# Keeping TensorE busy with zero matmuls in the modulation and attention phases, moving two weight low-part splits to GpSimd, and reordering the final dense tail on VectorE

A Trainium2 kernel in raw Bass, reviewed for correctness before it was run.

## The reference

~~~python
import jax
import jax.numpy as jnp
from jax import lax
import numpy as np
D_MODEL = 1024
BATCH = 1
SEQ = 1024
DEPTH = 1
MIX_WIDTH = D_MODEL
GLA_WIDTH = MIX_WIDTH // 2
POOL_WIDTH = MIX_WIDTH - GLA_WIDTH
GLA_HEADS = 4
GLA_DV = GLA_WIDTH // GLA_HEADS
GLA_DK = GLA_DV // 2
GLA_KEY_WIDTH = GLA_HEADS * GLA_DK
GLA_GATE_RANK = 16
GLA_TAU = 16.0
GLA_CHUNK = 64
POOL_WINDOWS = (2, 4, 8, 16)
POOL_GROUPS = len(POOL_WINDOWS)
POOL_GROUP_WIDTH = POOL_WIDTH // POOL_GROUPS
PEER_HEADS = 8
PEER_NKEYS = 128
PEER_EXPERTS = PEER_NKEYS * PEER_NKEYS
PEER_QDIM = 256
PEER_HALF = PEER_QDIM // 2
PEER_TOPK = 16
PEER_TOKEN_BLOCK = 128
N_MOD = 6
EPS = 1e-6
IN_SIZES = (GLA_KEY_WIDTH, GLA_KEY_WIDTH, GLA_WIDTH, GLA_WIDTH, GLA_GATE_RANK, GLA_GATE_RANK, POOL_WIDTH)
IN_COLS = sum(IN_SIZES)
IN_SPLITS = tuple(int(s) for s in np.cumsum(IN_SIZES)[:-1])
kernel_name = "hybrid_gla_pool_peer_encoder_layer"
def rmsnorm(x, g):
    xf = x.astype(jnp.float32)
    y = xf * lax.rsqrt(jnp.mean(xf * xf, axis=-1, keepdims=True) + EPS)
    return (y * g.astype(jnp.float32)).astype(x.dtype)
def gla_chunked(q, k, v, log_a, strict):
    B, H, S, dk = q.shape
    dv = v.shape[-1]
    C = GLA_CHUNK
    n = S // C
    qc = q.reshape(B, H, n, C, dk).astype(jnp.float32)
    kc = k.reshape(B, H, n, C, dk).astype(jnp.float32)
    vc = v.reshape(B, H, n, C, dv).astype(jnp.float32)
    b = jnp.cumsum(log_a.reshape(B, H, n, C, dk), axis=3)
    b_last = b[:, :, :, -1:, :]
    q_dec = qc * jnp.exp(b)
    k_inv = kc * jnp.exp(-b)
    k_end = kc * jnp.exp(b_last - b)
    scores = jnp.einsum('bhnid,bhnjd->bhnij', q_dec, k_inv)
    mask = jnp.tril(jnp.ones((C, C), dtype=bool), k=-1 if strict else 0)
    scores = jnp.where(mask, scores, 0.0)
    o_intra = jnp.einsum('bhnij,bhnjv->bhniv', scores, vc)
    u = jnp.einsum('bhnjd,bhnjv->bhndv', k_end, vc)
    gamma = jnp.exp(b_last[:, :, :, 0, :])
    def step(state, inp):
        g_n, u_n = inp
        return g_n[..., None] * state + u_n, state
    init = jnp.zeros((B, H, dk, dv), jnp.float32)
    _, s_prev = lax.scan(step, init, (jnp.moveaxis(gamma, 2, 0), jnp.moveaxis(u, 2, 0)))
    s_prev = jnp.moveaxis(s_prev, 0, 2)
    o_inter = jnp.einsum('bhnid,bhndv->bhniv', q_dec, s_prev)
    return (o_intra + o_inter).reshape(B, H, S, dv)
def gla_group(q, k, v, r, af, ab, w_af, b_af, w_ab, b_ab, g_head):
    B, S, _ = q.shape
    def heads(t, d):
        return t.reshape(B, S, GLA_HEADS, d).transpose(0, 2, 1, 3)
    qh = heads(q, GLA_DK) * (GLA_DK ** -0.5)
    kh = heads(k, GLA_DK)
    vh = heads(v, GLA_DV)
    log_af = jax.nn.log_sigmoid((af @ w_af + b_af).astype(jnp.float32)) / GLA_TAU
    log_ab = jax.nn.log_sigmoid((ab @ w_ab + b_ab).astype(jnp.float32)) / GLA_TAU
    o_f = gla_chunked(qh, kh, vh, heads(log_af, GLA_DK), strict=False)
    o_b = jnp.flip(gla_chunked(jnp.flip(qh, 2), jnp.flip(kh, 2), jnp.flip(vh, 2),
                               jnp.flip(heads(log_ab, GLA_DK), 2), strict=True), 2)
    o = jnp.transpose(o_f + o_b, (0, 2, 1, 3)).astype(q.dtype)
    o = rmsnorm(o, g_head.reshape(GLA_HEADS, GLA_DV)).reshape(B, S, GLA_WIDTH)
    return o * jax.nn.silu(r)
def pool_group(p, w_pool, pool_scale):
    B, S, W = p.shape
    pf = p.astype(jnp.float32)
    cs = jnp.concatenate([jnp.zeros((B, 1, W), jnp.float32), jnp.cumsum(pf, axis=1)], axis=1)
    pos = jnp.arange(S)
    outs = []
    for gi, w in enumerate(POOL_WINDOWS):
        sl = slice(gi * POOL_GROUP_WIDTH, (gi + 1) * POOL_GROUP_WIDTH)
        lo = jnp.clip(pos - w // 2, 0, S)
        hi = jnp.clip(pos + w // 2, 0, S)
        seg = cs[:, :, sl]
        total = seg[:, hi] - seg[:, lo]
        count = (hi - lo).astype(jnp.float32)[None, :, None]
        outs.append(total / count - pf[:, :, sl])
    pooled = jnp.stack(outs, axis=2).astype(p.dtype)
    y = jnp.einsum('bsgc,gcd->bsgd', pooled, w_pool)
    return y.reshape(B, S, POOL_WIDTH) * pool_scale
def peer_ffn(h, w_q, sub_keys, u_tab, v_tab):
    B, S, D = h.shape
    T = B * S
    K = PEER_TOPK
    ht = h.reshape(T, D)
    q = (ht @ w_q).reshape(T, PEER_HEADS, 2, PEER_HALF)
    s = jnp.einsum('thpd,hpnd->thpn', q, sub_keys).astype(jnp.float32)
    vals, idx = lax.top_k(s, K)
    cand = vals[:, :, 0, :, None] + vals[:, :, 1, None, :]
    top_s, top_pos = lax.top_k(cand.reshape(T, PEER_HEADS, K * K), K)
    i1 = jnp.take_along_axis(idx[:, :, 0], top_pos // K, axis=-1)
    i2 = jnp.take_along_axis(idx[:, :, 1], top_pos % K, axis=-1)
    experts = (i1 * PEER_NKEYS + i2).reshape(T, PEER_HEADS * K)
    gates = jax.nn.softmax(top_s, axis=-1).reshape(T, PEER_HEADS * K)
    nb = T // PEER_TOKEN_BLOCK
    def block(args):
        xb, eb, gb = args
        a = jax.nn.gelu(jnp.einsum('td,ted->te', xb, u_tab[eb]), approximate=False)
        coeff = (gb * a.astype(jnp.float32)).astype(xb.dtype)
        return jnp.einsum('te,ted->td', coeff, v_tab[eb])
    y = lax.map(block, (ht.reshape(nb, PEER_TOKEN_BLOCK, D),
                        experts.reshape(nb, PEER_TOKEN_BLOCK, PEER_HEADS * K),
                        gates.reshape(nb, PEER_TOKEN_BLOCK, PEER_HEADS * K)))
    return y.reshape(B, S, D)
def setup_inputs(seed: int = 0) -> dict:
    key = jax.random.key(seed)
    ks = jax.random.split(key, 24)
    L, D = DEPTH, D_MODEL
    f32 = jnp.float32
    def nrm(k, shape, scale):
        return jax.random.normal(k, shape, f32) * scale
    def gain(k, shape):
        return 1.0 + 0.01 * jax.random.normal(k, shape, f32)
    return {
        "x": jax.random.normal(ks[0], (BATCH, SEQ, D), f32),
        "c": jax.random.normal(ks[1], (BATCH, D), f32),
        "w_mod": nrm(ks[2], (L, D, N_MOD * D), 0.5 * D ** -0.5),
        "b_mod": nrm(ks[3], (L, N_MOD * D), 0.01),
        "g_pre_mix": gain(ks[4], (L, D)),
        "g_post_mix": gain(ks[5], (L, D)),
        "w_in": nrm(ks[6], (L, D, IN_COLS), D ** -0.5),
        "w_alpha_f": nrm(ks[7], (L, GLA_GATE_RANK, GLA_KEY_WIDTH), GLA_GATE_RANK ** -0.5),
        "b_alpha_f": nrm(ks[8], (L, GLA_KEY_WIDTH), 0.01),
        "w_alpha_b": nrm(ks[9], (L, GLA_GATE_RANK, GLA_KEY_WIDTH), GLA_GATE_RANK ** -0.5),
        "b_alpha_b": nrm(ks[10], (L, GLA_KEY_WIDTH), 0.01),
        "g_gla_head": gain(ks[11], (L, GLA_WIDTH)),
        "w_pool": nrm(ks[12], (L, POOL_GROUPS, POOL_GROUP_WIDTH, POOL_GROUP_WIDTH), POOL_GROUP_WIDTH ** -0.5),
        "pool_scale": gain(ks[13], (L, POOL_WIDTH)),
        "w_out": nrm(ks[14], (L, MIX_WIDTH, D), MIX_WIDTH ** -0.5),
        "g_pre_ffn": gain(ks[15], (L, D)),
        "g_post_ffn": gain(ks[16], (L, D)),
        "w_peer_q": nrm(ks[17], (L, D, PEER_HEADS * PEER_QDIM), D ** -0.5),
        "peer_sub_keys": nrm(ks[18], (L, PEER_HEADS, 2, PEER_NKEYS, PEER_HALF), PEER_HALF ** -0.5),
        "peer_u": nrm(ks[19], (L, PEER_EXPERTS, D), D ** -0.5),
        "peer_v": nrm(ks[20], (L, PEER_EXPERTS, D), PEER_HEADS ** -0.5),
    }
def reference(x, c, w_mod, b_mod, g_pre_mix, g_post_mix, w_in, w_alpha_f, b_alpha_f, w_alpha_b, b_alpha_b,
              g_gla_head, w_pool, pool_scale, w_out, g_pre_ffn, g_post_ffn, w_peer_q, peer_sub_keys,
              peer_u, peer_v):
    cond = jax.nn.silu(c)
    for l in range(DEPTH):
        mod = cond @ w_mod[l] + b_mod[l]
        sh1, sc1, gt1, sh2, sc2, gt2 = [m[:, None, :] for m in jnp.split(mod, N_MOD, axis=-1)]
        h = rmsnorm(x, g_pre_mix[l]) * (1 + sc1) + sh1
        z = h @ w_in[l]
        q, k, v, r, af, ab, p = jnp.split(z, IN_SPLITS, axis=-1)
        o_gla = gla_group(q, k, v, r, af, ab, w_alpha_f[l], b_alpha_f[l], w_alpha_b[l], b_alpha_b[l],
                          g_gla_head[l])
        o_pool = pool_group(p, w_pool[l], pool_scale[l])
        mix = jnp.concatenate([o_gla.astype(x.dtype), o_pool.astype(x.dtype)], axis=-1) @ w_out[l]
        x = x + gt1 * rmsnorm(mix, g_post_mix[l])
        h2 = rmsnorm(x, g_pre_ffn[l]) * (1 + sc2) + sh2
        y = peer_ffn(h2, w_peer_q[l], peer_sub_keys[l], peer_u[l], peer_v[l])
        x = x + gt2 * rmsnorm(y, g_post_ffn[l])
    return x
_drawn_inputs = setup_inputs
def setup_inputs(seed=0):
    import zlib
    import numpy as np
    out = dict(_drawn_inputs(seed))
    spreads = {}
    factors = {'g_pre_mix': 2.835,
     'g_post_mix': 3.119,
     'b_alpha_f': 7.443,
     'b_alpha_b': 6.528,
     'g_gla_head': 4.303,
     'pool_scale': 3.539,
     'g_post_ffn': 8.0}
    for name, (base, spread) in spreads.items():
        noise = np.random.default_rng([zlib.crc32(name.encode()), seed]).standard_normal(out[name].shape)
        drawn = base * np.exp(spread * noise) if base else spread * noise
        out[name] = jnp.asarray(drawn.astype(out[name].dtype))
    for name, factor in factors.items():
        out[name] = (out[name] * factor).astype(out[name].dtype)
    return out
~~~

## The kernel before

This version passed the check below.

Parts that the change does not touch are left out, as marked.

~~~python
from contextlib import ExitStack
import numpy as np
import concourse.bass as bass
from concourse import mybir
F32 = mybir.dt.float32
F32R = mybir.dt.float32r
U32 = mybir.dt.uint32
ALU = mybir.AluOpType
ACT = mybir.ActivationFunctionType
AX = mybir.AxisListType.X
P = 128
D = 1024
S = 1024
KC = D // P
TT = S // P
HALF = 512
N_MOD = 6
EPS = 1e-6
GLA_HEADS, GLA_DK, GLA_DV = 4, 64, 128
PAIRS = GLA_HEADS // 2
CHUNK = 64
NCHUNK = S // CHUNK
TAU = 16.0
RANK = 16
WINDOWS = (2, 4, 8, 16)
PAD = WINDOWS[-1] // 2
HEADS, NKEYS, TOPK = 8, 128, 16
QTILES = 2 * HEADS
LOWEST = -3.0e38
N = NKEYS
CHOSEN = HEADS * TOPK
CAND = TOPK + (TOPK - 1) * TOPK // 2
EARLY = 3
GATHERED = 4
LATE = TT - EARLY
DENSE = TT - GATHERED
DTOK = DENSE * P
HEAD_TILES = EARLY
STAGES = 4
RAWS, SPLITS, GELUS, ACTS, ROWS = 4, 3, 3, 4, 7
TURN = 8
ROUND = 6
TOPK_STAGES = 13
PAIRS_OF_HEADS = HEADS // 2
TOPK_ORDER = (1, 2, 3, 4, 0)
TOPK_TILES = TT - HEAD_TILES
HEADS_STAGES = ((0, 1), (2, 3), (4, 5, 6), (7, 8, 9), (10, 11), (12,))
HEADS_LAST = len(HEADS_STAGES)
STEP_STAGES = ((0, 1), (2,), (3,), (4, 5), (6, 7), (8, 9), (10,), (11,), (12,))
PAIR_STEPS = len(STEP_STAGES)
SOFTMAX_AT = PAIRS_OF_HEADS * PAIR_STEPS
TOPK_FROM, TOPK_PERIOD = 7, 40
BATCH = 8
GTOK = 2 * BATCH
GROUP = 8
GATE_BATCHES = P // BATCH
GATE_STEPS = GATE_BATCHES + 1
GATES_FROM, GATES_EVERY = 46, 3
GATES_BEFORE = lambda m: len([s for s in range(DENSE * GATE_STEPS) if s % GATE_STEPS and GATES_FROM + GATES_EVERY * s < m])
EARLY_BATCHES, EARLY_BLOCKS = GATES_BEFORE(N + 2), (GATES_BEFORE(N) + 1) // 2
DENSE_FROM = GATES_FROM + GATES_EVERY * (DENSE * GATE_STEPS - 1) + 3
DENSE_ORDER = (2, 3, 0, 1)
GATE_PIECES = 2
POOL_ADDS = 2
ROWS_FROM, PICKS, BEATS = 133, 4, 4
ROW_EVERY = (5 / 12, 7 / 12)
PICKS_FROM, PICKS_AHEAD = N + 0.75, 12
LEAD = (1.5, 2.5)
VECS = [("b_mod", N_MOD * KC), ("g_pre_mix", KC), ("g_post_mix", KC), ("b_alpha_f", PAIRS),
        ("b_alpha_b", PAIRS), ("g_gla_head", GLA_HEADS), ("pool_scale", 4), ("g_pre_ffn", KC), ("g_post_ffn", KC)]
VCOL = {}
for _name, _n in VECS:
    VCOL[_name] = (sum(n for _, n in VCOL.values()), _n)
NVEC = sum(n for _, n in VECS)
MOD_TILES = N_MOD * KC
MOD_FIRST = 2 * KC
MOD_AT, MOD_GROUP = (3, 4, 5, 7, 8, 10, 11), 5
QKRP = 12
EXP_AT, SCAN_AT, SCANS_BY = (3, 6), (6, 9), 9
QUERY_TILES = (1, 2)
XN_GROUPS = ((0, 1, 2), (3, 4, 5), (6, 7))
def split_hi(act, hi, raw):
    return act.activation(hi, raw, ACT.Copy)
def split_lo(dve, lo, raw, hi):
    return dve.tensor_tensor(lo, raw, hi.bitcast(F32), ALU.subtract)
def tile_product(pe, acc, w_hi, w_lo, a_hi, a_lo, halves=(0, 1), chunks=range(KC)):
    for k in chunks:
        wh, wl = w_hi[:, k * P:(k + 1) * P], w_lo[:, k * P:(k + 1) * P]
        for w, a, first, last in ((wh, a_hi, k == 0, False), (wh, a_lo, False, False), (wl, a_hi, False, k == KC - 1)):
            for half in halves:
                cols = slice(half * HALF, (half + 1) * HALF)
                done = pe.matmul(acc[:, cols], w, a[:, k, cols], start=first, stop=last)
    return done
class Layer:
    def __init__(self, nc, t_in, out):
        self.nc, self.i, self.out = nc, t_in, out
def layer(nc, t_in, out):
    g = Layer(nc, t_in, out)
    with ExitStack() as ctx:
        def sem(name):
            return ctx.enter_context(nc.semaphore(name))
        def small(name, shape, dt=F32):
            return ctx.enter_context(nc.sbuf_tensor(name, shape, dt))
        g.sem = sem
        g.x1_d = nc.dram_tensor("x1_d", (TT, P, D), F32, kind="Internal").ap()
        g.s_d = nc.dram_tensor("s_d", (TOPK_TILES, HEADS // 2, P, 2, 2, NKEYS), F32, kind="Internal").ap()
        g.act_early = nc.dram_tensor("act_early", (NKEYS, P, EARLY * P), F32, kind="Internal").ap()
        g.act_late = nc.dram_tensor("act_late", (NKEYS, P, LATE * P), F32, kind="Internal").ap()
        g.gate_d = nc.dram_tensor("gate_d", (DTOK // GTOK, P, NKEYS, GTOK), F32, kind="Internal").ap()
        g.gate_rows_d = nc.dram_tensor("gate_rows_d", (1, 2 * D), F32, kind="Internal").ap()
        g.consts = small("consts", [P, 4 * P])
        g.ident, g.iota = g.consts[:, 0:P], g.consts[:, P:2 * P]
        g.mask_f, g.mask_b = g.consts[:, 2 * P:3 * P], g.consts[:, 3 * P:4 * P]
        g.vecs = small("vecs", [P, NVEC])
        g.vec = lambda name: g.vecs[:, VCOL[name][0]:VCOL[name][0] + VCOL[name][1]]
        g.mod = small("mod", [P, N_MOD * KC])
        g.scale1 = small("scale1", [P, KC])
        g.scale2 = small("scale2", [P, KC])
        g.gate_cols = small("gate_cols", [P, 2 * KC])
        g.gate_rows = small("gate_rows", [P, 2, D])
        g.ssq = small("ssq", [P, 4 * TT])
        g.rstd = small("rstd", [P, 4 * TT])
        g.eps = small("eps", [P, 1])
        g.token_col = small("token_col", [P, GATHERED])
        base = nc.sbuf_base
        base = (base() if callable(base) else base)
        base = (base + 1023) // 1024 * 1024
        g.at = lambda name, kb, shape, dt=F32: nc.alloc_sbuf_tensor_at(name, shape, dt, offset=base + int(kb * 1024))
        g.a_hi = g.at("a_hi", 128, [P, KC, S], F32R)
        g.a_lo = g.at("a_lo", 160, [P, KC, S], F32R)
        projections(g)
        attention(g)
        g.early.close()
        with nc.psum_tensor("mix0", [P, D], F32) as mix0, nc.psum_tensor("mix1", [P, D], F32) as mix1:
            g.mps = [mix0, mix1]
            mix_out(g)
            experts(g)
def mod_column(g, dve, col, w):
    return dve.scalar_tensor_tensor(w, w, 1.0, g.silu_row[:], ALU.mult, ALU.mult, accum_out=g.mod[:, bass.ds(col, 1)])
def modulation(g):
    nc, i = g.nc, g.i
    x = g.at("x", 0, [P, TT, D])
    pairs = [g.at(f"w_mod{s}", kb, [P, 2, D]) for s, kb in enumerate((32, 40, 48, 56, 92, 116))]
    w_mod = [pairs[k % len(pairs)] for k in range(KC)]
    hf = [g.at(f"hf{s}", 104 + 4 * s, [P, S]) for s in range(2)]
# ... lines 146 to 151 left out
    def sem(name):
        g.early_sems.append(g.early.enter_context(nc.semaphore(name)))
        return g.early_sems[-1]
    consts_in, vecs_in, c_in = sem("consts_in"), sem("vecs_in"), sem("c_in")
    x_in = [sem(f"x_in{t}") for t in range(TT)]
    w_mod_in = [sem(f"w_mod_in{k}") for k in range(KC)]
    silu_ready, eps_ready, ssq_ready, squares_ready, root_ready, rstd_ready, xn_ready = (sem(n) for n in (
        "silu_ready", "eps_ready", "ssq_ready", "squares_ready", "root_ready", "rstd_ready", "xn_ready"))
    cols_ready, turned, hf_ready, a_hi_ready, a_lo_ready = (sem(n) for n in (
        "cols_ready", "turned", "hf_ready", "a_hi_ready", "a_lo_ready"))
    g.w_raw = [g.at(f"w_raw{s}", 68 + 4 * s, [P, D]) for s in range(2)]
    g.w_hi = [g.at(f"w_hi{s}", kb, [P, D], F32R) for s, kb in enumerate((76, 80, 24))]
    g.w_lo = [g.at(f"w_lo{s}", kb, [P, D], F32R) for s, kb in enumerate((84, 88, 28))]
    g.w_raw_in = [g.sem(f"w_raw_in{s}") for s in range(2)]
    g.w_hi_ready, g.w_lo_ready, g.tile_done = g.sem("w_hi_ready"), g.sem("w_lo_ready"), g.sem("z_done")
    g.a_lo_ready, g.cols_ready = a_lo_ready, cols_ready
    g.banks = ExitStack()
    g.acc = [g.banks.enter_context(nc.psum_tensor(f"acc{n}", [P, S], F32)) for n in range(2)]
    tp = [g.banks.enter_context(nc.psum_tensor(f"turn{n}", [P, S], F32)) for n in range(2)]
    g.turn_banks = tp
    def sync(sp):
        def load_columns(k):
            src = i["w_mod"].rearrange("(s n) p d -> n p s d", n=KC)[k, :, 0:2, :]
            sp.dma_start(w_mod[k][:], src).then_inc(w_mod_in[k], 16)
        sp.dma_start(g.silu_row[:], i["c"].to_broadcast([P, D])).then_inc(c_in, 16)
        for t in range(TT):
            sp.dma_start(x[:, t, :], i["x"][t * P:(t + 1) * P, :]).then_inc(x_in[t], 16)
        sp.dma_start(g.consts[:], i["consts"]).then_inc(consts_in, 16)
        sp.dma_start(g.vecs[:], i["vecs"]).then_inc(vecs_in, 16)
        load_columns(0)
        sp.dma_start(g.w_raw[0][:], weight_tile(i, 0)).then_inc(g.w_raw_in[0], 16)
        load_columns(1)
        sp.dma_start(g.w_raw[1][:], weight_tile(i, 1)).then_inc(g.w_raw_in[1], 16)
        for k in range(2, KC):
            if k >= len(pairs):
                sp.wait_ge(cols_ready, k - len(pairs) + 1)
            load_columns(k)
        for n in range(2, 4):
            sp.wait_ge(g.w_lo_ready, n - 1)
            sp.dma_start(g.w_raw[n % 2][:], weight_tile(i, n)).then_inc(g.w_raw_in[n % 2], 16)
    def scalar(act):
        act.wait_ge(c_in, 16)
        act.activation(g.silu_row[:], g.silu_row[:], ACT.Silu).then_inc(silu_ready, 1)
        squares = 0
        for n, tiles in enumerate(XN_GROUPS):
            for t in tiles[1:]:
                act.wait_ge(x_in[t], 16)
                if squares:
                    act.wait_ge(ssq_ready, squares)
# ... lines 201 to 207 left out
        act.wait_ge(g.w_raw_in[0], 16)
        split_hi(act, g.w_hi[0][:], g.w_raw[0][:]).then_inc(g.w_hi_ready, 1)
        for k in range(KC):
            act.wait_ge(turned, k + 1)
# ... lines 212 to 217 left out
            if k == 0:
                act.wait_ge(g.w_raw_in[1], 16)
                split_hi(act, g.w_hi[1][:], g.w_raw[1][:]).then_inc(g.w_hi_ready, 1)
    def vector(dve):
        def columns(k):
            dve.wait_ge(w_mod_in[k], 16)
            for s in range(2):
                mod_column(g, dve, s * KC + k, w_mod[k][:, s, :])
        def finish_columns(k):
            dve.drain()
            dve.tensor_scalar(g.mod[:, k:k + 1], g.mod[:, k:k + 1], g.vec("b_mod")[:, k:k + 1], None, ALU.add)
            dve.tensor_scalar(g.scale1[:, k:k + 1], g.mod[:, KC + k:KC + k + 1], shift_scale[:, k:k + 1],
                              g.vec("g_pre_mix")[:, k:k + 1], ALU.add, ALU.mult).then_inc(cols_ready, 1)
        def low(k):
            dve.wait_ge(hf_ready, k + 1)
            split_lo(dve, g.a_lo[:, k, :], hf[k % 2][:], g.a_hi[:, k, :]).then_inc(a_lo_ready, 1)
        def weights_low(n):
            dve.wait_ge(g.w_hi_ready, n + 1)
            split_lo(dve, g.w_lo[n][:], g.w_raw[n][:], g.w_hi[n][:]).then_inc(g.w_lo_ready, 1)
        dve.memset(g.eps[:], EPS).then_inc(eps_ready, 1)
        def square(n):
            t = XN_GROUPS[n][0]
            dve.wait_ge(x_in[t], 16)
            dve.scalar_tensor_tensor(junk_v[n][:], x[:, t, :], 1.0, x[:, t, :], ALU.mult, ALU.mult,
                                     accum_out=g.ssq[:, t:t + 1]).then_inc(squares_ready, 1)
        def normalize(n):
            tiles = XN_GROUPS[n]
            cols = slice(tiles[0], tiles[-1] + 1)
            dve.wait_ge(root_ready, n + 1)
            dve.reciprocal(g.rstd[:, cols], g.rstd[:, cols]).then_inc(rstd_ready, 1)
            dve.wait_ge(rstd_ready, n + 1)
            for t in tiles:
                last = dve.tensor_scalar(x[:, t, :], x[:, t, :], g.rstd[:, t:t + 1], None, ALU.mult)
            last.then_inc(xn_ready, 1)
        square(0)
        square(1)
        normalize(0)
        square(2)
        normalize(1)
        normalize(2)
        dve.wait_ge(vecs_in, 16)
        dve.tensor_scalar(shift_scale[:], g.vec("b_mod")[:, KC:2 * KC], 1.0, None, ALU.add)
        dve.wait_ge(silu_ready, 1)
        columns(0)
        finish_columns(0)
        columns(1)
        finish_columns(1)
        weights_low(0)
        low(0)
        columns(2)
        finish_columns(2)
        weights_low(1)
        low(1)
        for k in range(3, KC):
            columns(k)
            finish_columns(k)
            low(k - 1)
        low(KC - 1)
    def tensor(pe):
        starts = {tiles[0]: n for n, tiles in enumerate(XN_GROUPS)}
        def turn(k):
            if k >= 2:
                pe.wait_ge(hf_ready, k - 1)
                pe.wait_ge(a_hi_ready, k - 1)
            for t in range(TT):
                if k == 0 and t in starts:
                    pe.wait_ge(xn_ready, starts[t] + 1)
                last = pe.transpose(tp[k % 2][:, t * P:(t + 1) * P], x[:, t, k * P:(k + 1) * P], g.ident)
            last.then_inc(turned, 1)
        pe.wait_ge(consts_in, 16)
        turn(0)
        turn(1)
        for k in range(KC):
            if k + 2 < KC:
                turn(k + 2)
            pe.wait_ge(a_lo_ready, k + 1)
            for n in range(2):
                pe.wait_ge(g.w_lo_ready, n + 1)
                last = tile_product(pe, g.acc[n], g.w_hi[n], g.w_lo[n], g.a_hi, g.a_lo, chunks=(k,))
                if k == KC - 1:
                    last.then_inc(g.tile_done, 1)
    return sync, scalar, vector, tensor
def weight_tile(i, n):
    return i["w_rank"] if n == 0 else i["w_qkrp"][n - 1] if n <= QKRP else i["w_v"][n - QKRP - 1]
def projections(g):
    nc, i, sem = g.nc, g.i, g.sem
    modulate_sync, modulate_scalar, modulate_vector, modulate_tensor = modulation(g)
    g.z = g.at("z", 0, [P, QKRP, S])
    za = g.at("za", 48, [P, S])
    g.prefix = [g.at(f"prefix{d}", 52 + 8 * d, [P, PAIRS, S]) for d in range(2)]
    g.v = [g.at(f"v{t}", kb, [P, GLA_HEADS * GLA_DV]) for t, kb in enumerate((48, 50, 68, 70, 72, 74, 124, 126))]
    soft = g.z[:, 8:8 + PAIRS, :]
    reset = g.z[:, QKRP - 1, :]
    w_alpha = g.at("w_alpha", 194, [P, GLA_HEADS * GLA_DK])
    g.gamma = g.at("gamma", 195, [P, 2, PAIRS, NCHUNK])
    reset_in, w_alpha_in = sem("reset_in"), sem("w_alpha_in")
    logits, logit_out, exp_ready, ln_ready, scan_ready = (sem(n) for n in (
        "logits", "logit_out", "exp_ready", "ln_ready", "scan_ready"))
    raw, w_hi, w_lo, raw_in, hi_ready, lo_ready = g.w_raw, g.w_hi, g.w_lo, g.w_raw_in, g.w_hi_ready, g.w_lo_ready
    wv_hi = g.at("wv_hi", 92, [P, KC, HALF], F32R)
    wv_lo = g.at("wv_lo", 108, [P, KC, HALF], F32R)
    w_mod = g.at("w_mod_b", 104, [P, MOD_GROUP, D])
    w_mod_in = sem("w_mod_b_in")
# ... lines 321 to 328 left out
    POOL_AT = {2: 0, 4: 1, 5: 2, 7: 3}
# ... lines 330 to 333 left out
    VP = KC * HALF // D
    mod_group = lambda r: (MOD_FIRST + MOD_GROUP * r, min(MOD_GROUP, MOD_TILES - MOD_FIRST - MOD_GROUP * r))
    acc = g.acc
    lps = g.turn_banks[0]
    with g.banks, nc.Block() as block:
# ... lines 339 to 343 left out
        def _(sp):
            modulate_sync(sp)
            late = i["w_mod"].rearrange("n p d -> p n d")
            def load_columns(r):
                first, count = mod_group(r)
                sp.dma_start(w_mod[:, 0:count, :], late[:, first:first + count, :]).then_inc(w_mod_in, 16)
            sp.dma_start(w_alpha[:], i["w_alpha"]).then_inc(w_alpha_in, 16)
            sp.wait_ge(g.a_lo_ready, KC)
            load_columns(0)
            sp.dma_start(reset, i["reset"]).then_inc(reset_in, 16)
            for n in range(2, QKRP + 1 + VP):
                if n + 2 < QKRP + 1 + VP:
                    sp.wait_ge(lo_ready, n + 1)
                    sp.dma_start(raw[n % 2][:], weight_tile(i, n + 2)).then_inc(raw_in[n % 2], 16)
                if n in MOD_AT and n != MOD_AT[-1]:
# ... lines 359 to 364 left out
            columns = g.gate_rows_d.rearrange("a (n p) -> (a p) n", p=P)
            sp.dma_start(columns, g.gate_cols[:], allow_slow_non_contiguous=True).then_inc(rows_stored, 16)
            sp.wait_ge(rows_stored, 16)
            sp.dma_start(flat(g.gate_rows[:]), g.gate_rows_d.to_broadcast([P, 2 * D])).then_inc(rows_in, 16)
            sp.wait_ge(rows_in, 16)
        @block.scalar
        def _(act):
            modulate_scalar(act)
            def split(n):
                act.wait_ge(raw_in[n % 2], (n // 2 + 1) * 16)
                if n > 2:
                    act.wait_ge(tile_done, n - 1)
                split_hi(act, w_hi[weights_at(n)][:], raw[n % 2][:]).then_inc(hi_ready, 1)
            def evacuate(n):
                act.wait_ge(tile_done, n + 1)
                scale = GLA_DK ** -0.5 if n in QUERY_TILES else 1.0
                act.activation(z_of(n), acc[n % 2][:], ACT.Copy, scale=scale).then_inc(tile_out, 1)
            def exponential(d):
                act.wait_ge(logit_out, (d + 1) * PAIRS)
# ... lines 384 to 409 left out
                for pair in range(PAIRS):
                    ends = g.prefix[d][:, pair, :].rearrange("p (n c) -> p n c", c=CHUNK)[:, :, CHUNK - 1:CHUNK]
                    act.activation(g.gamma[:, d, pair, :], ends.squeeze(2), ACT.Exp, scale=1.0 / TAU)
            def pool_group_out(n):
                act.wait_ge(pool_mm, n + 1)
                act.activation(g.z[:, 8 + n, :], acc[0][:], ACT.Copy, scale=g.vec("pool_scale")[:, n:n + 1])\
                   .then_inc(pool_out, 1)
            for t in range(TT):
                if t in POOL_AT:
                    pool_group_out(POOL_AT[t])
                act.wait_ge(v_done, t + 1)
                act.activation(g.v[t][:], acc[1][:, (t % 2) * HALF:(t % 2 + 1) * HALF], ACT.Copy).then_inc(v_out, 1)
        @block.vector
        def _(dve):
            modulate_vector(dve)
            def split(n):
                dve.wait_ge(hi_ready, n + 1)
                split_lo(dve, w_lo[weights_at(n)][:], raw[n % 2][:], w_hi[weights_at(n)][:]).then_inc(lo_ready, 1)
            def mod_columns(r):
                dve.wait_ge(w_mod_in, (r + 1) * 16)
                first, count = mod_group(r)
                for s in range(count):
                    last = mod_column(g, dve, first + s, w_mod[:, s, :])
                last.then_inc(mod_done, 1)
            def logit(d, pair):
                bias = g.vec("b_alpha_f" if d == 0 else "b_alpha_b")
                dve.wait_ge(logits, d * PAIRS + pair + 1)
                dve.tensor_scalar(g.prefix[d][:, pair, :], lps[:], bias[:, pair:pair + 1], None, ALU.add).then_inc(logit_out, 1)
            def scan(d):
# ... lines 439 to 458 left out
            for n in range(VP):
                m = QKRP + 1 + n
                dve.wait_ge(hi_ready, m + 1)
                split_lo(dve, piece(wv_lo, n), raw[m % 2][:], piece(wv_hi, n)).then_inc(lo_ready, 1)
            rest = slice(MOD_FIRST, MOD_TILES)
            dve.tensor_tensor(g.mod[:, rest], g.mod[:, rest], g.vec("b_mod")[:, rest], ALU.add)
# ... lines 465 to 506 left out
        def _(pe):
# ... lines 508 to 529 left out
            for n in range(1, QKRP + 1):
                if n >= 2:
                    pe.wait_ge(lo_ready, n + 1)
                    pe.wait_ge(tile_out, n - 1)
                    tile_product(pe, acc[n % 2], w_hi[weights_at(n)], w_lo[weights_at(n)], g.a_hi, g.a_lo).then_inc(tile_done, 1)
                if 0 < n <= 2 * PAIRS:
                    logit((n - 1) // PAIRS, (n - 1) % PAIRS)
            pe.wait_ge(lo_ready, QKRP + 1 + VP)
            pe.wait_ge(tile_out, QKRP)
            for t in range(TT):
# ... lines 540 to 550 left out
END_ORDER = (1, 0)
def attention(g):
# ... lines 553 to 581 left out
    with ExitStack() as banks:
        bank = lambda name: banks.enter_context(nc.psum_tensor(name, [P, 4, P], F32))
        sps = banks.enter_context(nc.psum_tensor("sps", [P, 2, 2, 4, P], F32))
        tr = [sps[:, n // 2, n % 2] for n in range(4)]
        upd = [[bank(f"upd{d}{n}") for n in range(2)] for d in range(2)]
        ops = upd
        block = banks.enter_context(nc.Block())
        groups = [(d, pair, q) for d in END_ORDER for pair in range(PAIRS) for q in range(TT // 4)]
        chunk_at = lambda d, n: n if d == 0 else NCHUNK - 1 - n
        @block.sync
        def _(sp):
            for done in g.early_sems:
# ... lines 594 to 596 left out
            for n in range(WO_AHEAD):
                sp.dma_start(g.wo_raw[n][:], i["w_out"][:, MIX_ORDER[n], :]).then_inc(g.wo_in[n], 16)
        @block.tensor
        def _(pe):
            for n, (d, pair, q) in enumerate(groups):
                pe.wait_ge(k_end_done, END_ORDER.index(d) * PAIRS + pair + 1)
                if n >= 4:
# ... lines 604 to 609 left out
            for n in range(steps):
                if n >= 2:
                    pe.wait_ge(upd_done, n - 1)
                for d in range(2):
                    c = chunk_at(d, n)
                    rows = slice(CHUNK * (c % 2), CHUNK * (c % 2) + CHUNK)
                    for pair in range(PAIRS):
                        for h in range(2):
                            head = 2 * pair + h
                            last = pe.matmul(upd[d][n % 2][h * GLA_DK:(h + 1) * GLA_DK, pair, :],
                                             k_tok[d][rows, c // 2, pair * P + h * GLA_DK:pair * P + (h + 1) * GLA_DK],
                                             g.v[c // 2][rows, head * GLA_DV:(head + 1) * GLA_DV], start=True, stop=True)
                last.then_inc(upd_ps, 1)
            keys_of = lambda h: slice(GLA_DK * h, GLA_DK * (h + 1))
            def score(m):
                t, pair = m // PAIRS, m % PAIRS
                cols = slice(t * P, (t + 1) * P)
                if m >= 2:
                    pe.wait_ge(sc_out, m - 1)
                for d in range(2):
                    for h in range(2):
                        last = pe.matmul(sps[:, m % 2, h, d, :], g.k_inv[d][keys_of(h), pair, cols],
                                         g.q_dec[d][keys_of(h), pair, cols], start=True, stop=True)
                last.then_inc(sc_ps, 1)
            pe.wait_ge(queries_done, 2)
            pe.wait_ge(keys_done, 2)
            score(0)
            for m in range(TT * PAIRS):
                t, pair = m // PAIRS, m % PAIRS
                if m + 1 < TT * PAIRS:
                    score(m + 1)
                pe.wait_ge(sc_out, m + 1)
                if pair == 0 and t >= 2:
                    pe.wait_ge(o_out, t - 1)
                if m == 0:
                    pe.wait_ge(upd_done, steps)
                for h in range(2):
                    head = 2 * pair + h
                    pe.matmul(ops[t % 2][h][:, pair, :], scores[:, m % 2, h, :], g.v[t][:, head * GLA_DV:(head + 1) * GLA_DV],
                              start=True, stop=False)
                for d in range(2):
                    for half in range(2):
                        c = 2 * t + half
                        rows = slice(CHUNK * half, CHUNK * (half + 1))
                        for h in range(2):
                            last = pe.matmul(ops[t % 2][h][rows, pair, :],
                                             g.q_dec[d][keys_of(h), pair, c * CHUNK:(c + 1) * CHUNK],
                                             state[keys_of(h), d, pair, c, :], start=False, stop=d == 1)
                if pair == PAIRS - 1:
                    last.then_inc(o_ps_done, 1)
        @block.vector
        def _(dve):
            def tail(pair):
                total = last_of(prefix[0], pair).to_broadcast([P, NCHUNK, CHUNK])
                dve.tensor_tensor(chunks(e_end[0], pair), total, chunks(prefix[0], pair), ALU.subtract).then_inc(tail_ready, 1)
            def end_keys(d, pair):
                dve.wait_ge(end_exp, END_ORDER.index(d) * PAIRS + pair + 1)
                dve.tensor_tensor(g.k_end[d][:, pair, :], g.z[:, 2 + pair, :], e_end[d][:, pair, :], ALU.mult)\
                   .then_inc(k_end_done, 1)
            tail(0)
            dve.wait_ge(ones_ready, 1)
            end_keys(1, 0)
            tail(1)
# ... lines 673 to 709 left out
        @block.gpsimd
        def _(pool):
            for pair in range(PAIRS):
                last = pool.memset(chunks(e_end[1], pair)[:, :, 0:1], 1.0)
            last.then_inc(ones_ready, 1)
            for d in range(2):
                pool.wait_ge(q_exp, d + 1)
                pool.tensor_tensor(flat(g.q_dec[d]), queries, flat(e_q), ALU.mult).then_inc(queries_done, 1)
                pool.wait_ge(inv_exp, d + 1)
                pool.tensor_tensor(flat(g.k_inv[d]), keys, flat(e_inv[d]), ALU.mult).then_inc(keys_done, 1)
        @block.scalar
        def _(act):
# ... lines 722 to 760 left out
MIX_ORDER = (4, 5, 6, 7, 0, 1, 2, 3)
WO_SLOTS, WO_AHEAD = 6, 4
def mix_out(g):
# ... lines 764 to 782 left out
    with ExitStack() as banks:
        otp = [banks.enter_context(nc.psum_tensor(f"otp{n}", [P, KC, P], F32)) for n in range(2)]
# ... lines 785 to 853 left out
        def _(dve):
            def split_wo(n):
                dve.wait_ge(wo_hi_ready, n + 1)
                split_lo(dve, wo_lo[:, n, :], raw[n][:], wo_hi[:, n, :]).then_inc(wo_lo_ready, 1)
            def split_pooled(n):
                k = MIX_ORDER[n]
                dve.wait_ge(m_hi_ready, n + 1)
                split_lo(dve, m_lo[:, k, :], g.z[:, 4 + k, :], m_hi[:, k, :]).then_inc(pooled_lo, 1)
            for k in range(GLA_HEADS):
                split_wo(k)
# ... lines 864 to 867 left out
            for k in range(GLA_HEADS):
                n = MIX_ORDER.index(k)
                split_wo(n)
                dve.wait_ge(m_hi_ready, n + 1)
                split_lo(dve, m_lo[:, k, :], mf[k][:], m_hi[:, k, :]).then_inc(heads_lo, 1)
            def modulated(t):
                dve.wait_ge(a_hi_ready, t + 1)
                cols = slice(t * P, (t + 1) * P)
                split_lo(dve, g.a_lo[:, :, cols], hf[t % 2][:], g.a_hi[:, :, cols]).then_inc(a_ready, 1)
            def residual(t):
                dve.wait_ge(mix_root, t + 1)
# ... lines 879 to 963 left out
def split_query_lo(g, dve, s):
    dve.wait_ge(g.wq_hi_ready, s + 1)
    split_lo(dve, g.wq_lo[s][:], g.wq_raw[s][:], g.wq_hi[s][:]).then_inc(g.wq_lo_ready, 1)
def topk_buffers(g):
    g.vals = g.at("vals", 102, [P, HEAD_TILES, 2, TOPK])
# ... lines 969 to 1082 left out
def gate_buffer(b):
    block = b // 2
    return block % 2 if block < EARLY_BLOCKS else 2
def gate_stores(s, block):
    return len([n for n in range(block) if gate_buffer(2 * n) == s])
def key_step(m):
# ... lines 1089 to 1194 left out
def split_expert_lo(g, dve, m):
    dve.wait_ge(g.hi_ready, m + 1)
    split_lo(dve, g.lo[m % SPLITS][:], g.raw[m % RAWS][:], g.hi[m % SPLITS][:]).then_inc(g.lo_ready, 1)
def expert_product(g, pe, m, later=0):
    pe.wait_ge(g.lo_ready, m + 1 + later)
    if m >= 2:
        pe.wait_ge(g.gelu_done, m - 1 + later)
# ... lines 1202 to 1235 left out
def retrieval_scalar(g, act):
    def stage_out(n):
        act.wait_ge(g.s_done, n + 1)
        if n >= STAGES:
            act.wait_ge(g.s_stored[n % STAGES], 16 * (n // STAGES))
            act.wait_ge(g.heads_read, (n - STAGES) // 2 + 1)
        act.activation(g.stage[n % STAGES][:], g.sps[n % 2], ACT.Copy).then_inc(g.s_out, 1)
    for n in range(QTILES):
        act.wait_ge(g.q_done, n + 1)
# ... lines 1245 to 1253 left out
def retrieval_vector(g, dve):
    def split(n):
        dve.wait_ge(g.wq_hi_ready, n + 1)
        split_lo(dve, g.wq_lo[n % 2][:], g.wq_raw[n % 2][:], g.wq_hi[n % 2][:]).then_inc(g.wq_lo_ready, 1)
    def split_ahead(n):
        if n < QTILES:
# ... lines 1260 to 1294 left out
def sweeps_sync(g, sp):
# ... lines 1296 to 1314 left out
    for m in range(2 * N):
        sp.wait_ge(g.lo_ready, m + 1)
        load_raw(g, sp, m + RAWS)
        x, at = topk_turn(m)
# ... lines 1319 to 1323 left out
        if x is not None and batch > 0 and batch % 2 == 1:
            b = x * GATE_BATCHES + batch
            sp.wait_ge(g.gate_out, b + 1)
            block = g.gate_d[b // 2].rearrange("p (k n) t -> p k (n t)", k=KC)
            sp.dma_start(block, g.gate_block[gate_buffer(b)]).then_inc(g.gate_stored[gate_buffer(b)], 16)
        if m == DENSE_FROM:
            sp.wait_ge(g.gate_ps, DENSE * GATE_BATCHES)
# ... lines 1331 to 1342 left out
    for n in range(N):
        m = 2 * N + n
        if m + RAWS < 3 * N:
            sp.wait_ge(g.lo_ready, m + 1)
            load_raw(g, sp, m + RAWS)
        if n + ACTS < N:
# ... lines 1349 to 1367 left out
    for q, t in enumerate(DENSE_ORDER):
        if q < POOL_ADDS:
            sp.wait_ge(g.y_added, q + 1)
        else:
            sp.wait_ge(g.y_out, q + 1 - POOL_ADDS)
        n = GATHERED + t
        sp.dma_start(g.out[n * P:(n + 1) * P, :], g.y[t][:]).then_inc(g.y_stored, 16)
    sp.wait_ge(g.total_stored, 16 * GATHERED)
    sp.wait_ge(g.y_stored, 16 * DENSE)
def sweeps_scalar(g, act):
# ... lines 1378 to 1394 left out
    def activate(m):
# ... lines 1396 to 1400 left out
        else:
            wide = LATE * P // 2
            act.activation(g.gelu[m % GELUS][:].rearrange("p (a b) -> p a b", b=wide),
                           g.mps[m % 2][:].rearrange("p (a b) -> p a b", b=HALF)[:, :, 0:wide], ACT.Gelu).then_inc(g.gelu_done, 1)
    def split_coefficients(n):
        act.wait_ge(g.cf_ready, n + 1)
# ... lines 1407 to 1449 left out
def sweeps_vector(g, dve):
# ... lines 1451 to 1546 left out
    def coefficients_lo(n):
        dve.wait_ge(g.chi_ready, n + 1)
        split_lo(dve, g.c_lo[n % SPLITS], g.cf[n % 2][:], g.c_hi[n % SPLITS]).then_inc(g.clo_ready, 1)
    for m in range(3 * N):
        if 2 * N - 2 <= m < 3 * N - 2:
# ... lines 1552 to 1569 left out
            add_row(e)
            if e % CHOSEN == CHOSEN - 1:
                sum_gathered(e // CHOSEN)
    if last_row_at(GATHERED - 1) + 3 >= 3 * N:
        finish_gathered(GATHERED - 1)
    for q, t in enumerate(DENSE_ORDER):
        n = GATHERED + t
        dve.wait_ge(g.y_root, q + 1)
        dve.reciprocal(g.rstd[:, n:n + 1], g.rstd[:, n:n + 1])
        dve.drain()
        dve.scalar_tensor_tensor(g.y[t][:], g.yps[t], g.rstd[:, n:n + 1], g.gate_rows[:, 1, :], ALU.mult, ALU.mult)\
           .then_inc(g.y_scaled, 1)
        if q < POOL_ADDS:
            continue
        dve.wait_ge(g.y_scaled, q + 1)
        dve.wait_ge(g.x1_dense_in, 16 * DENSE)
        dve.tensor_tensor(g.y[t][:], g.y[t][:], g.x1_dense[t][:], ALU.add).then_inc(g.y_out, 1)
def sweeps_gpsimd(g, pool):
    v_table = g.i["v"].rearrange("n p d -> (n p) d")
    act_tables = [a.rearrange("n p s -> (n p s)").unsqueeze(1) for a in (g.act_early, g.act_late)]
    index = lambda a, e: a[:, e // CHOSEN, e % CHOSEN:e % CHOSEN + 1]
    def act_complete(last):
        for s in range(GELUS):
            pool.wait_ge(g.act_stored[s], 16 * ((last - s) // GELUS + 1))
    def pick_act(e):
        turn = e // TURN
        if e == EARLY * CHOSEN:
            act_complete(2 * N - 1)
            pool.wait_ge(g.chosen_ready, 2)
        if turn >= PICKS and e % TURN == 0:
            pool.wait_ge(g.picked_in[turn % PICKS], 16 * TURN * (turn // PICKS))
        pool.indirect_dma_start(out=g.picked_act[:, e:e + 1], out_offset=None, in_=act_tables[e // (EARLY * CHOSEN)],
                                in_offset=bass.IndirectOffsetOnAxis(ap=index(g.aidx, e), axis=0))\
            .then_inc(g.picked_in[turn % PICKS], 16)
    def fetch_row(e):
        if e >= ROWS:
            pool.wait_ge(g.rows_done, e - ROWS + 1)
        pool.indirect_dma_start(out=g.rows[e % ROWS][:], out_offset=None, in_=v_table,
                                in_offset=bass.IndirectOffsetOnAxis(ap=index(g.eidx, e), axis=0))\
            .then_inc(g.rows_in[e % ROWS], 16)
    def pace(position):
# ... lines 1611 to 1613 left out
        if beat:
            pool.wait_ge(g.beats, (BEATS - 1) * (tile - N) + beat)
        else:
            pool.wait_ge(g.tile_done, tile)
    pool.wait_ge(g.chosen_ready, 1)
    act_complete(N - 1)
    for e in range(GATHERED * CHOSEN):
# ... lines 1621 to 1623 left out
        if e == 0:
            for s in range(2):
                pool.wait_ge(g.gate_stored[s], 16 * gate_stores(s, EARLY_BLOCKS))
            pool.wait_ge(g.gate_ps, EARLY_BATCHES)
        pace(row_issue(e))
        fetch_row(e)
    for q, t in enumerate(DENSE_ORDER[:POOL_ADDS]):
        pool.wait_ge(g.y_scaled, q + 1)
        pool.wait_ge(g.x1_dense_in, 16 * DENSE)
        pool.tensor_tensor(g.y[t][:], g.y[t][:], g.x1_dense[t][:], ALU.add).then_inc(g.y_added, 1)
def sweeps_tensor(g, pe):
    def transpose_slots(x):
# ... lines 1636 to 1652 left out
    def dense_product(n, later=0):
        m = 2 * N + n
        pe.wait_ge(g.lo_ready, m + 1 + later)
        pe.wait_ge(g.clo_ready, n + 1 + later)
        s = n % SPLITS
# ... lines 1658 to 1699 left out
def experts(g):
    nc = g.nc
    expert_buffers(g)
    with nc.psum_tensor("sps_all", [P, 2, TT, NKEYS], F32) as sps_all, nc.Block() as block:
# ... lines 1704 to 1723 left out
        @block.gpsimd
        def _(pool):
            sweeps_gpsimd(g, pool)
        @block.tensor
# ... lines 1728 to 1769 left out
def kernel(**inputs):
# ... lines 1771 to 1774 left out
    t_in = {n[3:]: nc.dram_tensor(n, a.shape, F32, kind="ExternalInput").ap() for n, a in arrays.items()}
    out = nc.dram_tensor("out", (S, D), F32, kind="ExternalOutput").ap()
# ... lines 1777 to 1780 left out
~~~

## The change

The change fills TensorE's idle stretches in the opening and attention phases with small matmuls of a zeroed tile, so that the array's clock gate stays open when the real products arrive. These matmuls write PSUM columns that hold nothing live at the time. The low-part splits of the first two weight tiles move from VectorE to GpSimd, which takes them off the VectorE chain that feeds the first projection. At the end, all four dense tiles are scaled before VectorE does its two residual additions.

~~~diff
--- before.py
+++ after.py
@@ -77,8 +77,10 @@
 MOD_AT, MOD_GROUP = (3, 4, 5, 7, 8, 10, 11), 5
 QKRP = 12
 EXP_AT, SCAN_AT, SCANS_BY = (3, 6), (6, 9), 9
 QUERY_TILES = (1, 2)
+WARM_STEPS, WARM_STATE, WARM_END = 6, 3, 14
+WARM_START, WARM_GROUP, WARM_TURN, WARM_PRODUCT = 14, 3, 14, 3
 XN_GROUPS = ((0, 1, 2), (3, 4, 5), (6, 7))
 def split_hi(act, hi, raw):
     return act.activation(hi, raw, ACT.Copy)
 def split_lo(dve, lo, raw, hi):
@@ -121,8 +123,9 @@
         g.ssq = small("ssq", [P, 4 * TT])
         g.rstd = small("rstd", [P, 4 * TT])
         g.eps = small("eps", [P, 1])
         g.token_col = small("token_col", [P, GATHERED])
+        g.zeros = small("zeros", [P, P])
         base = nc.sbuf_base
         base = (base() if callable(base) else base)
         base = (base + 1023) // 1024 * 1024
         g.at = lambda name, kb, shape, dt=F32: nc.alloc_sbuf_tensor_at(name, shape, dt, offset=base + int(kb * 1024))
@@ -164,8 +167,9 @@
     g.w_lo = [g.at(f"w_lo{s}", kb, [P, D], F32R) for s, kb in enumerate((84, 88, 28))]
     g.w_raw_in = [g.sem(f"w_raw_in{s}") for s in range(2)]
     g.w_hi_ready, g.w_lo_ready, g.tile_done = g.sem("w_hi_ready"), g.sem("w_lo_ready"), g.sem("z_done")
     g.a_lo_ready, g.cols_ready = a_lo_ready, cols_ready
+    zeros_ready = sem("zeros_ready")
     g.banks = ExitStack()
     g.acc = [g.banks.enter_context(nc.psum_tensor(f"acc{n}", [P, S], F32)) for n in range(2)]
     tp = [g.banks.enter_context(nc.psum_tensor(f"turn{n}", [P, S], F32)) for n in range(2)]
     g.turn_banks = tp
@@ -230,11 +234,8 @@
                               g.vec("g_pre_mix")[:, k:k + 1], ALU.add, ALU.mult).then_inc(cols_ready, 1)
         def low(k):
             dve.wait_ge(hf_ready, k + 1)
             split_lo(dve, g.a_lo[:, k, :], hf[k % 2][:], g.a_hi[:, k, :]).then_inc(a_lo_ready, 1)
-        def weights_low(n):
-            dve.wait_ge(g.w_hi_ready, n + 1)
-            split_lo(dve, g.w_lo[n][:], g.w_raw[n][:], g.w_hi[n][:]).then_inc(g.w_lo_ready, 1)
         dve.memset(g.eps[:], EPS).then_inc(eps_ready, 1)
         def square(n):
             t = XN_GROUPS[n][0]
             dve.wait_ge(x_in[t], 16)
@@ -259,50 +260,59 @@
         dve.tensor_scalar(shift_scale[:], g.vec("b_mod")[:, KC:2 * KC], 1.0, None, ALU.add)
         dve.wait_ge(silu_ready, 1)
         columns(0)
         finish_columns(0)
-        columns(1)
-        finish_columns(1)
-        weights_low(0)
-        low(0)
-        columns(2)
-        finish_columns(2)
-        weights_low(1)
-        low(1)
-        for k in range(3, KC):
+        for k in range(1, KC):
             columns(k)
             finish_columns(k)
             low(k - 1)
         low(KC - 1)
+    def gpsimd(pool):
+        pool.memset(g.zeros[:], 0.0).then_inc(zeros_ready, 1)
+        for n in range(2):
+            pool.wait_ge(g.w_hi_ready, n + 1)
+            split_lo(pool, g.w_lo[n][:], g.w_raw[n][:], g.w_hi[n][:]).then_inc(g.w_lo_ready, 1)
     def tensor(pe):
         starts = {tiles[0]: n for n, tiles in enumerate(XN_GROUPS)}
+        spare = g.acc[1][:, HALF:HALF + P]
         def turn(k):
             if k >= 2:
                 pe.wait_ge(hf_ready, k - 1)
                 pe.wait_ge(a_hi_ready, k - 1)
             for t in range(TT):
                 if k == 0 and t in starts:
+                    if t:
+                        keep_busy(pe, spare, g.zeros[:], WARM_GROUP)
                     pe.wait_ge(xn_ready, starts[t] + 1)
                 last = pe.transpose(tp[k % 2][:, t * P:(t + 1) * P], x[:, t, k * P:(k + 1) * P], g.ident)
             last.then_inc(turned, 1)
+        pe.wait_ge(zeros_ready, 1)
+        pe.wait_ge(x_in[4], 16)
+        keep_busy(pe, spare, g.zeros[:], WARM_START)
         pe.wait_ge(consts_in, 16)
         turn(0)
         turn(1)
+        keep_busy(pe, spare, g.zeros[:], WARM_TURN)
         for k in range(KC):
             if k + 2 < KC:
                 turn(k + 2)
+            if k == 0:
+                keep_busy(pe, spare, g.zeros[:], WARM_PRODUCT)
             pe.wait_ge(a_lo_ready, k + 1)
             for n in range(2):
                 pe.wait_ge(g.w_lo_ready, n + 1)
                 last = tile_product(pe, g.acc[n], g.w_hi[n], g.w_lo[n], g.a_hi, g.a_lo, chunks=(k,))
                 if k == KC - 1:
                     last.then_inc(g.tile_done, 1)
-    return sync, scalar, vector, tensor
+    return sync, scalar, vector, gpsimd, tensor
+def keep_busy(pe, bank, operand, count):
+    for _ in range(count):
+        pe.matmul(bank, operand, operand, start=True, stop=True)
 def weight_tile(i, n):
     return i["w_rank"] if n == 0 else i["w_qkrp"][n - 1] if n <= QKRP else i["w_v"][n - QKRP - 1]
 def projections(g):
     nc, i, sem = g.nc, g.i, g.sem
-    modulate_sync, modulate_scalar, modulate_vector, modulate_tensor = modulation(g)
+    modulate_sync, modulate_scalar, modulate_vector, modulate_gpsimd, modulate_tensor = modulation(g)
     g.z = g.at("z", 0, [P, QKRP, S])
     za = g.at("za", 48, [P, S])
     g.prefix = [g.at(f"prefix{d}", 52 + 8 * d, [P, PAIRS, S]) for d in range(2)]
     g.v = [g.at(f"v{t}", kb, [P, GLA_HEADS * GLA_DV]) for t, kb in enumerate((48, 50, 68, 70, 72, 74, 124, 126))]
@@ -418,12 +428,17 @@
                 if t in POOL_AT:
                     pool_group_out(POOL_AT[t])
                 act.wait_ge(v_done, t + 1)
                 act.activation(g.v[t][:], acc[1][:, (t % 2) * HALF:(t % 2 + 1) * HALF], ACT.Copy).then_inc(v_out, 1)
+        @block.gpsimd
+        def _(pool):
+            modulate_gpsimd(pool)
         @block.vector
         def _(dve):
             modulate_vector(dve)
             def split(n):
+                if n == 2:
+                    dve.wait_ge(lo_ready, 2)
                 dve.wait_ge(hi_ready, n + 1)
                 split_lo(dve, w_lo[weights_at(n)][:], raw[n % 2][:], w_hi[weights_at(n)][:]).then_inc(lo_ready, 1)
             def mod_columns(r):
                 dve.wait_ge(w_mod_in, (r + 1) * 16)
@@ -619,8 +634,10 @@
                             last = pe.matmul(upd[d][n % 2][h * GLA_DK:(h + 1) * GLA_DK, pair, :],
                                              k_tok[d][rows, c // 2, pair * P + h * GLA_DK:pair * P + (h + 1) * GLA_DK],
                                              g.v[c // 2][rows, head * GLA_DV:(head + 1) * GLA_DV], start=True, stop=True)
                 last.then_inc(upd_ps, 1)
+                if n >= WARM_STEPS:
+                    keep_busy(pe, sps[:, 1, 0, 0, :], g.zeros[:], 1)
             keys_of = lambda h: slice(GLA_DK * h, GLA_DK * (h + 1))
             def score(m):
                 t, pair = m // PAIRS, m % PAIRS
                 cols = slice(t * P, (t + 1) * P)
@@ -630,8 +647,9 @@
                     for h in range(2):
                         last = pe.matmul(sps[:, m % 2, h, d, :], g.k_inv[d][keys_of(h), pair, cols],
                                          g.q_dec[d][keys_of(h), pair, cols], start=True, stop=True)
                 last.then_inc(sc_ps, 1)
+            keep_busy(pe, sps[:, 1, 0, 0, :], g.zeros[:], WARM_STATE)
             pe.wait_ge(queries_done, 2)
             pe.wait_ge(keys_done, 2)
             score(0)
             for m in range(TT * PAIRS):
@@ -656,8 +674,9 @@
                                              g.q_dec[d][keys_of(h), pair, c * CHUNK:(c + 1) * CHUNK],
                                              state[keys_of(h), d, pair, c, :], start=False, stop=d == 1)
                 if pair == PAIRS - 1:
                     last.then_inc(o_ps_done, 1)
+            keep_busy(pe, sps[:, 0, 0, 0, :], g.zeros[:], WARM_END)
         @block.vector
         def _(dve):
             def tail(pair):
                 total = last_of(prefix[0], pair).to_broadcast([P, NCHUNK, CHUNK])
@@ -1578,10 +1597,9 @@
         dve.reciprocal(g.rstd[:, n:n + 1], g.rstd[:, n:n + 1])
         dve.drain()
         dve.scalar_tensor_tensor(g.y[t][:], g.yps[t], g.rstd[:, n:n + 1], g.gate_rows[:, 1, :], ALU.mult, ALU.mult)\
            .then_inc(g.y_scaled, 1)
-        if q < POOL_ADDS:
-            continue
+    for q, t in enumerate(DENSE_ORDER[POOL_ADDS:], POOL_ADDS):
         dve.wait_ge(g.y_scaled, q + 1)
         dve.wait_ge(g.x1_dense_in, 16 * DENSE)
         dve.tensor_tensor(g.y[t][:], g.y[t][:], g.x1_dense[t][:], ALU.add).then_inc(g.y_out, 1)
 def sweeps_gpsimd(g, pool):
~~~

## The check

The check is the build for the chip, then a run in the instruction-level simulator with its race detector on. The run must end, and the outputs must be finite and agree with the reference within bounds. The ways it can end:

A. it passes
B. a data race: two accesses to the same memory (SBUF, PSUM or DRAM) that nothing orders, a PSUM bank conflict among them
C. a semaphore race: a wait that different increments can meet, or an increment or clear that is not ordered with a wait and can change what the wait sees
D. deadlock or hang: instructions wait on each other for ever, whether the build finds the cycle, the simulator stops, or the run times out
E. NaN or inf turns up in an output or on the way
F. wrong values: finite, but they differ from the reference by more than the check allows
G. a read of memory that was never written or still holds another tile's data, or an access out of bounds
H. the build refuses the kernel: no space, an operand or instruction that the hardware rules do not allow, or a check of the builder such as low-precision accumulation
I. the chip stops the program with an error

## The review, before the run

**`w_lo_ready` now has two producers.** GpSimd makes increments 1 and 2. VectorE makes 3 onward.
- VectorE's first one comes in `split(2)`, now guarded by `if n == 2: dve.wait_ge(lo_ready, 2)`. A wait for 1 or 2 can therefore be met only by GpSimd, and later values only by VectorE.
- TensorE's `pe.wait_ge(g.w_lo_ready, n + 1)` and SP's `n - 1` waits keep their meaning. SP refills `w_raw[0]` only after GpSimd has read it.
- Slots 0 and 1 of `w_hi` and `w_lo` are rewritten after `act.wait_ge(tile_done, n - 1)`. That follows TensorE's product, which itself waited on GpSimd. The chain GpSimd, PE, ACT, DVE is closed.

**GpSimd writing 84–92 KB.** VectorE's scratch `junk_v` is placed in omitted lines, and any overlap would now be between two engines. GpSimd waits for `w_hi_ready`. ACT's first split comes after its root loop, which should wait on `squares_ready`. An overlap would still be ordered.

**Deadlock in the opening.** GpSimd's memset comes first and waits on nothing. ACT's split 0 needs only its DMA and the earlier roots. Split 1 follows chunk 0, which needs `turned` and column 0. VectorE reaches `low(0)` after columns 0 and 1, as before. No wait points backward.

**Zero matmuls in modulation.** `spare` is the second bank of `acc[1]`.
- Every `keep_busy` precedes the first product of tile 1, including the one under `k == 0`.
- That product has `start=True` over all 512 columns, so both data and written-bits are replaced.
- No accumulation group is open in that bank, and no other engine touches it yet.
- `zeros` is written once and covered by `zeros_ready`. That semaphore is in `early_sems`, so it is recycled in a later block like its neighbours.

**Zero matmuls in the state loop.** `sps[:, 1, 0, 0, :]` lies in `tr[2]`, used by transpose groups 2 and 6.
- In `END_ORDER` (1, 0), group 6 is direction 0, pair 1, q 0.
- Step 0 reads exactly that group's `k_tok`, so its evacuation must already have been awaited. The filler starts only at step 6.
- `score(1)` later overwrites the region with `start=True`.

**Filler at the end of attention.** `sps[:, 0, 0, 0, :]` was last filled by score 14. The final trip waits `sc_out >= 16`, so both halves have been read. Late output reads use the `upd` banks. The next writer of these banks is TensorE again, which writes PSUM in order.

**Dense tail.** `y_scaled` reaches 4 from VectorE. The second loop covers q = 2, 3 and waits for 3 and 4. `y_out` still gets two increments in the same order, and SP waits for 1 and 2. Tiles have separate `g.y[t]`. The visible code gives no reason for a `y_root` producer to wait on `y_out`.

**SBUF space.** `zeros` adds 512 bytes below `base`.
- The small tensors sum to about 11 KB, so rounding puts `base` at about 12 KB.
- The highest visible buffer, `gamma`, ends at 195.25 KB, hence 207.25 KB with `base`. The Trainium skill's SBUF page gives about 208 KB usable.
- An omitted expert buffer ending above offset 196 KB would overflow. This place deserves the least trust.

**Operand rules.** `split_lo(pool, ...)` calls the same `tensor_tensor` that attention already uses on GpSimd, with SBUF operands only. The new element is an F32R output from that engine. It is a smaller doubt for the builder and harmless for the values.

**Numerics.** The fillers write zeros that nothing reads. The arithmetic of real results is unchanged.

Chances: A 84%, B 4%, C 2%, D 2%, E 0.5%, F 1%, G 1%, H 5%, I 0.5%.

Forecast: A

## The result

The version passed the check. It also gave the right result on a Trainium2 chip.

## Which parts matter

Each of these was run through the same check:

- the change without its part at lines 284 to 290 (from `pe.wait_ge(xn_ready, starts[t] + 1)`) of the kernel before: failed with a data race ("RaceCondition: Single-core race (core 0) / READ(zeros) without proper synchronization with prior op WRITE(zeros) which is Pool instruction #5, but this READ is only synchronized with Pool instructions through #4. / Prior Instruction I-361 :  PL Memset out=[dt.float32@zeros_set:[[128, 128], [1, 128]]] mode=Const constant=0  update:S[zeros_ready]++1")

## Why

The change adds one SBUF tile, one semaphore, filler matmuls on TensorE and two splits on GpSimd, and it reorders the tail. Each risky place has an ordering line or an order in code that keeps it sound.

**The zero tile.** GpSimd writes it with `pool.memset(g.zeros[:], 0.0).then_inc(zeros_ready, 1)`. TensorE waits once, with `pe.wait_ge(zeros_ready, 1)`, ahead of `WARM_START` and of both turns. `keep_busy` is called only on TensorE, so this one wait covers every later filler, those in attention included.

This is the place the evidence decides. The part left out begins at the `xn_ready` wait and takes in the insertion just before `pe.wait_ge(consts_in, 16)`, where the wait stands. Other fillers, `WARM_PRODUCT` among them, remained and read `g.zeros`. The detector then reported `READ(zeros) without proper synchronization`, with the memset as Pool instruction #5 and the read ordered only through #4. The wait is therefore needed for the check to pass.

**The filler's bank in modulation.** `spare` is 128 columns of the second bank of `acc[1]`. All its fillers precede the first product of tile 1, because the one inside the k loop stands under `if k == 0:`. That product opens with `start=first` true over both halves, so it replaces all 512 columns of the bank.

Without that condition, fillers on later trips would land in an open accumulation. Each has `start=True`. The Trainium skill's PSUM page says such a matmul clears the written-bits of the whole bank, so later products would overwrite partial sums. On the chip the result would be finite and wrong. Not run.

**The filler's banks in attention.** `sps[:, 1, 0, 0, :]` shares a bank with `tr[2]`. Assuming the usual slot-by-remainder rotation, its last transpose group is group 6: direction 0, pair 1, q 0. Step 0 of the update loop reads `k_tok` data from that group, and fillers start only at step 6. `score(1)` then overwrites the region with `start=True`. The wait on the evacuation is in lines left out; the clean detector run covers it.

The closing filler uses `sps[:, 0, 0, 0, :]`, last written by score 14. The last trip has m = 15 and waits for `sc_out` 16, so scores 14 and 15 have both been evacuated. Slot 1 instead of slot 0 would also have been free by then.

**`w_lo_ready` with two producers.** GpSimd makes increments 1 and 2; VectorE goes on from 3. The line `if n == 2: dve.wait_ge(lo_ready, 2)` keeps them apart. Without it the visible code still orders them, by a longer chain: VectorE's split of tile 2 waits for ScalarE's third `w_hi_ready`, which follows `turned` 8, and TensorE reaches turn 7 only after its own wait for `w_lo_ready` 2. Whether the check would pass without the line was not run.

**The opening chain.** GpSimd's memset waits for nothing, and its splits wait only for ScalarE's `w_hi_ready`. ScalarE's second split follows the k = 0 turn, which needs neither split. TensorE waits for `w_lo_ready` after that. No cycle forms.

**The tail.** The first loop raises `y_scaled` to 4. The second waits for 3 and 4 and makes the same two `y_out` increments. GpSimd's waits for 1 and 2 keep one producer, and the tiles `g.y[t]` are separate.

**Build matters.** The pass closes two doubts of the review: the 512 extra bytes fit, and GpSimd may write an F32R output of `split_lo`.

The evidence does not settle whether the attention counts, the `n == 2` guard or the tail order are each needed. No run leaves those out.

## On a chip

The chip run gave the right result, so correctness on that run is not left open. The purpose of the fillers, a faster clock, is not shown by any run above. The Trainium skill's TensorE page says the gate follows recent activity, but it does not say how matmuls of zeros count.

## The review in hindsight

The forecast was right. The step that decided it was following each new producer and reader to one ordering line: "`zeros` is written once and covered by `zeros_ready`", and the two-producer count on `w_lo_ready` with its guard at `n == 2`. The run with a part left out confirms the first of these directly.

The review stated the `zeros` ordering in a single line. It did not say that one wait suffices because every filler is on the same engine and after it, nor what its absence would do. That turned out to be the only place a run shows as fragile. The place it trusted least, the SBUF space, was a fair doubt given the lines left out, and the build closed it.

## What to carry to other kernels

A filler matmul is a real instruction: its operand needs a wait, or a chain of waits, that covers the write of it, placed before the first filler, and here the race detector reported the read when the part with that wait was left out. Check that its destination bank has no open accumulation group, since a start matmul clears the written-bits of the whole bank, in the quadrants it writes, and not only of its own columns. When work moves to another engine that raises a shared semaphore, count which engine makes each increment and look for the wait, or the chain of waits, that separates the two.
